# A change to a kernel

A Trainium2 kernel in raw Bass. Each change is traced through the code before it is run; then its result is given, and at the end why.

## The inputs

From the reference program:

~~~python
D_MODEL = 1024
BATCH = 1
SEQ = 256
DEPTH = 2
HEAD_DIM = 64
N_HEADS = 4
BRANCH_WIDTH = N_HEADS * HEAD_DIM
N_BRANCHES = 4
Q_BLOCK = 128
RMS_EPS = 1e-6
DSW_PATTERNS = ((128, 1), (512, 4), (2048, 16))
MLA_Q_RANK = 192
MLA_KV_RANK = 128
MLA_NOPE_DIM = 64
MLA_ROPE_DIM = 32
MLA_V_DIM = 64
ROPE_THETA = 10000.0
NSA_CMP_BLOCK = 32
NSA_CMP_STRIDE = 16
NSA_CMP_HIDDEN = 128
NSA_SEL_BLOCK = 64
NSA_TOP_N = 16
NSA_WINDOW = 512
NSA_KV_DIM = 64
NSA_FORCE_SCORE = 1e9
N_ALIBI_HEADS = 8
D_IN = sum(w for _, w in IN_SPLITS)
N_MIXERS = 2
N_ATTN_LAYERS = (DEPTH + 1) // 2
N_RWKV_LAYERS = DEPTH // 2
DA_HEADS = 8
DA_HEAD_DIM = D_MODEL // (2 * DA_HEADS)
DA_QBLOCK = 128
RMS_EPS_2 = 1e-5
RW_HEAD = 64
RW_HEADS = D_MODEL // RW_HEAD
RW_DECAY_LORA = max(32, int(round(1.8 * D_MODEL ** 0.5 / 32)) * 32)
RW_AAA_LORA = max(32, int(round(1.8 * D_MODEL ** 0.5 / 32)) * 32)
RW_MV_LORA = max(32, int(round(1.3 * D_MODEL ** 0.5 / 32)) * 32)
RW_GN_EPS = 64e-5
MOE_GROUPS = 4
def setup_inputs(seed=0):
    out = dict(first_inputs(seed))
    for name, value in second_inputs(seed + 1).items():
        if name != "x":
            out[name + "_2"] = value
    return out
def setup_inputs(seed=0):
    import zlib
    import numpy as np
    out = dict(_drawn_inputs(seed))
    spreads = {}
    factors = {'mla_q_norm': 7.563,
     'mla_kv_norm': 4.418,
     'nsa_b1': 8.0,
     'nsa_b2': 6.786,
     'b_merge': 8.0,
     'attn_subln_g_2': 6.259,
     'rw_w1_2': 8.0,
     'rw_w2_2': 8.0,
     'rw_a0_2': 5.66,
     'rw_k_k_2': 8.0,
     'rw_k_a_2': 7.034,
     'rw_lnx_g_2': 22.492,
     'rw_lnx_b_2': 24.318,
     'moe_rg_b_2': 8.0,
     'moe_re_b_2': 8.0}
    for name, (base, spread) in spreads.items():
        noise = np.random.default_rng([zlib.crc32(name.encode()), seed]).standard_normal(out[name].shape)
        drawn = base * np.exp(spread * noise) if base else spread * noise
        out[name] = __import__('jax').numpy.asarray(drawn.astype(out[name].dtype))
    for name, factor in factors.items():
        out[name] = (out[name] * factor).astype(out[name].dtype)
    return out
~~~

## The kernel

This version passes the check below. Parts that the changes do not touch are left out, as marked.

~~~python
import math
from contextlib import ExitStack
import numpy as np
import concourse.bass as bass
from concourse import mybir
F = mybir.dt.float32
ALU = mybir.AluOpType
ACT = mybir.ActivationFunctionType
AX = mybir.AxisListType.X
ADD, SUB, MUL, MAX, MIN = ALU.add, ALU.subtract, ALU.mult, ALU.max, ALU.min
P = 128
S = 256
D = 1024
NT = 2
KT = 8
L1 = 2
RING = 4
MORE = 4
SPARE = 1
# ... lines 20 to 22 left out
OWN = 5400
NEG = -1e30
E = 32
# ... lines 26 to 39 left out
        for tt in range(NT):
# ... lines 41 to 43 left out
    per_tile("bc", np.stack([np.where(dist >= 0, -sl_c[h] * dist, NEG) for h in HORD]))
# ... lines 45 to 50 left out
    for tt in range(NT):
# ... lines 52 to 97 left out
    def name(self, name):
        assert not self.known or self.at[name] == self.n, (name, self.at[name], self.n)
        self.at[name] = self.n
# ... lines 101 to 110 left out
    engine = None
# ... lines 112 to 120 left out
class Slots:
# ... lines 122 to 125 left out
        self.next, self.free, self.held, self.late = 0, [()] * len(self.tiles), set(), set()
# ... lines 127 to 134 left out
        old, self.free[i] = self.free[i], free
        self.of[name] = i
        return self.tiles[i], old
    def last(self, name):
# ... lines 139 to 152 left out
def bc(ap, shape):
    return ap.to_broadcast(shape)
def flat(a):
    return a.rearrange("p k s -> p (k s)")
def two(p, w):
    return p.rearrange("p (a n) -> p a n", a=2)[:, :, 0:w]
def u3(a):
    return a.rearrange("p (u n) -> p u n", n=64)
def at_(u):
    return u % 2 * 8 + u // 2
def blk_of(a, c, u):
    return a[64 * c:64 * c + 64, u * 64:(u + 1) * 64]
# ... lines 165 to 173 left out
def memory(nc, T, out, ctx):
# ... lines 175 to 181 left out
    m.dve, m.act, m.pool, m.pe = Done(sem("dve_done")), Done(sem("act_done")), Done(sem("pool_done")), Done(sem("pe_done"))
    m.engines = (m.dve, m.act, m.pool, m.pe)
    m.ps = Slots([ctx.enter_context(nc.psum_tensor(f"ps{i}", [P, 1024], F))[:, :] for i in range(4)])
# ... lines 185 to 195 left out
    m.hb = sb("hb", 2 * D).rearrange("p (t d) -> p t d", t=NT)
    m.hT = sb("hT", 2 * D).rearrange("p (k s) -> p k s", k=KT)
    m.mT = sb("mT", 2 * D).rearrange("p (k s) -> p k s", k=KT)
    m.small, m.small_at, m.small_next = sb("small", 256), {}, 0
    arena = m.arena = sb("arena", 21868)
# ... lines 201 to 206 left out
    tab = m.tab = {}
# ... lines 208 to 211 left out
        tab[k] = m.tcom[:, o:o + tabs[k].shape[1]]
# ... lines 213 to 235 left out
        tab[k] = carve(tabs[k].shape[1])
# ... lines 237 to 247 left out
    f.qT, f.kT = (carve(512).rearrange("p (j s) -> p j s", j=2) for _ in range(2))
# ... lines 249 to 263 left out
    f.rT, f.ksd, f.kwd = carve(256), carve(256), carve(256)
# ... lines 265 to 275 left out
    at[0] = OWN
    d.qT, d.kT = (carve(2048).rearrange("p (h s) -> p h s", h=8) for _ in range(2))
    d.v = carve(2048).rearrange("p (t n) -> p t n", t=NT)
    d.Sb, d.Pb, d.PTb = ([carve(512), carve(1024)] for _ in range(3))
    d.S2, d.P2 = ([carve(512), carve(1024)] for _ in range(2))
    at[0] = 0
    e = m.moe = Memory()
    e.acc = m.mT.rearrange("p k s -> p (k s)").rearrange("p (t d) -> p t d", t=NT)
# ... lines 284 to 293 left out
    e.hid = [m.hb[:, a, :] for a in range(2)]
    e.x2 = m.hb[:, 0, :]
    e.gu2, e.yb2 = [tab["cz0"], tab["cz1"][:, 0:512]], [m.hb[:, 1, 0:512], tab["cz1"][:, 512:1024]]
    own = [m.hb[:, 1, 512 + 256 * i:768 + 256 * i] for i in range(2)] + [carve(256), tab["cz1"][:, 0:256]]
    e.hs2, e.sg2 = ([b.rearrange("p (k a n) -> p k a n", k=4, a=2) for b in own[i::2]] for i in range(2))
# ... lines 299 to 302 left out
    assert at[0] <= OWN
    at[0] = OWN
# ... lines 305 to 315 left out
    r.Lc = big()
# ... lines 317 to 322 left out
    assert at[0] <= OWN
    at[0] = OWN
    r.kT = big()
    r.own = [arena[:, at[0] + 1024 * i:at[0] + 1024 * i + 1024] for i in range(2)]
    r.xx = big()
    r.rT, r.kk, r.aT = (big() for _ in range(3))
    r.vt = carve(2048).rearrange("p (t n) -> p t n", t=NT)
    r.own += [arena[:, at[0] + 1024 * i:at[0] + 1024 * i + 1024] for i in range(4)]
# ... lines 331 to 336 stand in the diff
    return m
def tensor_program(t, m):
    pe, act, dve, pool = m.pe, m.act, m.dve, m.pool
    tab, idn, hT, x = m.tab, m.idn, m.hT, m.x
    ps = m.ps
    ps.restart()
    def mm(lst, name=None):
        for n, (o, l, r, first, last) in enumerate(lst):
            i = t.matmul(o, l, r, start=first, stop=last, skip_group_check=True)
            if n == len(lst) - 1:
                i.then_inc(*pe.one(name))
    def mm_on(lst):
        for o, l, r, first, last in lst:
            t.matmul(o, l, r, start=first, stop=last, skip_group_check=True)
    def mm_to(lst, count, name):
        for n, (o, l, r, first, last) in enumerate(lst):
            i = t.matmul(o, l, r, start=first, stop=last, skip_group_check=True)
            if n == len(lst) - 1:
                i.then_inc(*pe.to(count, name))
    def tr(lst, name=None):
        for n, (o, a, e) in enumerate(lst):
# ... lines 358 to 360 left out
    def tile(name, *free):
        p, old = ps.take(name, *free)
        for engine, done in old:
            t.wait_ge(*engine(done))
        return p
    def proj_T(w, rhs, nk, outs):
        return [(o, w[:, k, c], rhs[:, k, :], k == 0, k == nk - 1) for o, c in outs for k in range(nk)]
    def proj_tok(lhs, w, nk, o, c):
        return [(o[i], lhs[:, k, i * P:(i + 1) * P], w[:, k, c], k == 0, k == nk - 1) for i in range(NT) for k in range(nk)]
    def tile_T(name, src, i):
        p = tile(name, (act, name + " out a"), (dve, name + " out b"))
        tr([(p[:, k * P:(k + 1) * P], src[:, i, k * P:(k + 1) * P], idn) for k in range(KT)], name)
    def head(p, h):
        return p[64 * (h % 2):64 * (h % 2) + 64, S * (h // 2):S * (h // 2) + S]
    def attn(T, score, vals, *ready):
# ... lines 376 to 388 left out
        def values():
            p = tile(f"{T} pv", (dve, f"{T} o"))
            for i in (1, 0):
                t.wait_ge(*act(f"{T} pt{i}"))
            mm([(head(p, h)[:, s * P:S], vals(h, s), m.PT[s][:, HORD.index(h), :], s == 0, s == 1)
                for k in range(2) for s in range(2) for h in (2 * k, 2 * k + 1)], f"{T} pv")
        return scores, turned, values
# ... lines 396 to 400 left out
    def first_layer(l):
        f, L = m.first, f"l{l} "
        qT, kT, v, gates = f.qT, f.kT, f.v, []
# ... lines 404 to 501 left out
        scores, turned, values = attn(L + "a", score_qk(qT, lambda hh, j: kT[64 * hh:64 * hh + 64, j]), place(v),
# ... lines 503 to 548 left out
        scores, turned, values = attn(L + "s", score_qk(f.qTc, lambda hh, j: f.ksd[64 * hh:64 * hh + 64, :]), lambda h, s: f.vs[:, s, :],
# ... lines 550 to 583 left out
        scores, turned, values = attn(L + "w", score_qk(f.qTc, lambda hh, j: f.kwd[64 * hh:64 * hh + 64, :]), lambda h, s: f.vw[:, s, :],
# ... lines 585 to 594 left out
        for s in range(2):
            w = S - s * P
            p = tile(L + f"d z{s}", (dve, L + f"d z{s}"))
            t.wait_ge(*act(L + "d kT"))
# ... lines 599 to 654 left out
        for half in halves:
# ... lines 656 to 674 left out
    def diff_attention():
# ... lines 676 to 690 left out
        def proj_v(half, i, ks=range(KT)):
# ... lines 692 to 711 left out
        def values(g, i):
            n = f"da{g}{i} "
            p = tile(n + "pv", (act, n + "o"))
            t.wait_ge(*act(n + "pt"))
            t.wait_ge(*act(f"da v{g // 2}"))
            lst = []
            for hl in range(2):
                for s in range(i + 1):
                    c, h = hl * (i + 1) + s, 2 * g + hl
                    lst.append((p[:, hl * P:(hl + 1) * P], d.PTb[i][:, c * P:(c + 1) * P], d.v[:, s, h * P:(h + 1) * P], s == 0, s == i))
            mm(lst, n + "pv")
# ... lines 723 to 728 left out
        def out(i, half, halves=range(2)):
            product("da", d.oT, i, range(4 * half, 4 * half + 4), act(f"da oT{i}{half} out a"), dve(f"da oT{i}{half} out b"), halves=halves)
# ... lines 731 to 781 left out
    def moe(l):
# ... lines 783 to 832 left out
        def several(pr, before, R):
# ... lines 834 to 861 left out
            dst = (psum[0][:, 512:1024], psum[1][:, 0:512], psum[1][:, 512:1024])
# ... lines 863 to 1022 left out
        ps.free = [((dve, M + "experts"), (act, M + "experts"))] * 2 + [((dve, M + "end"), (act, M + "experts"))] * 2
# ... lines 1024 to 1030 left out
    def rwkv():
        r = m.rw
        B = blocks(m)
# ... lines 1034 to 1040 left out
        def proj(name, ready, src, halves=range(2)):
# ... lines 1042 to 1062 left out
        mm([o for k in range(KT) for o in ((p[0:64, 0:256], lv[:, k, 0:64], r.xb[:, k, :], k == 0, k == 7),
                                           (p[64:128, 512:768], lv[:, k, 64:128], r.xc[:, k, :], k == 0, k == 7))], "rw wa")
        for half in range(2):
# ... lines 1066 to 1073 left out
        sq3 = flat(r.gt).rearrange("p (k s) -> p k s", k=KT)
# ... lines 1075 to 1099 left out
        t.wait_ge(*dve("rw rk"))
        mm([(p[32 * (k % 4):32 * (k % 4) + 32, 512 * (k // 4):512 * (k // 4) + 256], tab["hnd32"], r.xa[:, k, :], True, True)
            for k in range(KT)], "rw bon")
        def values(half):
            n = f"rw v{half}"
            p = tile(n, (act, n))
            o3 = p.rearrange("p (t n) -> p t n", t=NT)
            t.wait_ge(*m.w.landed(n))
            t.wait_ge(*dve("rw mix2"))
            mm(proj_tok(r.xc, wcols(m.w(n), KT, 512), KT, [o3[:, i, :] for i in range(NT)], slice(0, 512)), n)
        def pair(i, n, lhs, rhs):
            name = f"rw{i} {n}"
            p = tile(name, (dve, name + " out"))
# ... lines 1113 to 1129 stand in the diff
            mm([(blk_of(p, c, u), blk_of(B[i]["Y"], c, u), tab["i64"][64 * c:64 * c + 64, :], True, True) for u in range(16) for c in range(2)], name)
        def tokens(i, n, src):
            name = f"rw{i} {n}"
            p = tile(name, (act, name))
            tr([(p[:, k * P:(k + 1) * P], src[:, k, i * P:(i + 1) * P], idn) for k in range(KT)], name)
# ... lines 1135 to 1174 stand in the diff
        for i in range(NT):
# ... lines 1176 to 1235 stand in the diff
        def oT(i, half):
            name = f"rw oT{i}{half}"
            p = tile(name, (act, name + " out"))
# ... lines 1239 to 1250 stand in the diff
        seen(1, (0, 1))
        for i in range(NT):
            for half in range(2):
                oT(i, half)
                product("rw", r.oT, i, range(4 * half, 4 * half + 4), act(f"rw oT{i}{half} out"))
        join("rw", 1, range(NT))
    t.wait_ge(*pool("zeros"))
    mm([(ps.tiles[3][:, 0:256], m.mT[:, 0, 0:P], m.mT[:, 1, :], True, True) for _ in range(13)], "warm")
# ... lines 1259 to 1262 left out
    rare0 = moe(0)
    rwkv()
    rare1 = moe(1)
    rare0()
    rare1()
def blocks(m):
# ... lines 1269 to 1282 stand in the diff
    pe, act, dve, pool = m.pe, m.act, m.dve, m.pool
    tab, x, ps, sml, vcol, rrow = m.tab, m.x, m.ps, m.sml, m.vcol, m.rrow
    def after_own():
        if dve.n:
            v.wait_ge(*dve.all())
    def tt(o, a, b, op, name=None):
        after_own()
        v.tensor_tensor(o, a, b, op).then_inc(*dve.one(name))
    def ts(o, a, s1, s2, op0, op1, name=None):
        after_own()
        if op1 is None:
            v.tensor_scalar(o, a, s1, None, op0).then_inc(*dve.one(name))
        else:
            v.tensor_scalar(o, a, s1, s2, op0, op1).then_inc(*dve.one(name))
# ... lines 1297 to 1305 left out
    def cp(o, a, name=None):
        after_own()
        v.tensor_copy(o, a).then_inc(*dve.one(name))
# ... lines 1309 to 1311 left out
    def spread(n, a, name):
        st, mv = sml(f"{n} st", 12), sml(f"{n} mv", 2)
        for half in range(2):
# ... lines 1315 to 1317 left out
        v.bn_aggr(mv, st).then_inc(*dve.one())
        ts(mv[:, 1:2], mv[:, 1:2], 1e-5, None, ADD, None, name)
        return mv
    def norm_in(l, i):
# ... lines 1322 to 1328 left out
        v.wait_ge(*act(n + " sq"))
        ts(ss, ss, 1.0 / D, 1e-6, MUL, ADD, n + " ms")
        v.wait_ge(*act(n + " rms"))
        rec(ss, ss)
        ts(m.hb[:, i, :], x[:, i, :], ss, None, MUL, None, n + " scaled")
# ... lines 1334 to 1336 left out
        for k in range(4, KT):
            ts(m.hT[:, k, i * P:(i + 1) * P], p[:, k * P:(k + 1) * P], vcol("norm_g", 8 * l + k), None, MUL, None,
               n + " out b" if k == KT - 1 else None)
    def scores(n, T, p, Sb, SL, scale, bias, guard):
        s_ = Sb[:, 0:4 * SL]
        v.wait_ge(*pe(T + " score" + n))
        stt(s_.rearrange("p (a n) -> p a n", a=2), two(p, 2 * SL), scale, bias.rearrange("p (a n) -> p a n", a=2), MUL, ADD,
# ... lines 1344 to 1360 left out
    def attn(T, was, scale, bias, into):
# ... lines 1362 to 1366 left out
        def summed(gated=None):
            for i in (1, 0):
                normed(str(i), T, P * (i + 1), False, gated and gated(i))
# ... lines 1370 to 1373 left out
    def first_layer(l):
# ... lines 1375 to 1428 left out
        scored, summed, outputs = attn(L + "a", None if l == 0 else "l0 w", 0.125, lambda i: tab[f"ba{i}"], gated_into(0))
# ... lines 1430 to 1434 left out
        v.wait_ge(*act(L + "b sq"))
# ... lines 1436 to 1468 left out
        v.wait_ge(*pe(L + "b rT"))
# ... lines 1470 to 1489 left out
        scored, summed, outputs = attn(L + "s", L + "b", 0.125, lambda i: tab[f"bc{i}"], copied)
# ... lines 1491 to 1529 left out
        scored, summed, outputs = attn(L + "w", L + "n", 0.125, lambda i: tab[f"bc{i}"], added)
# ... lines 1531 to 1572 left out
    def final_norm(i):
# ... lines 1574 to 1577 left out
        v.wait_ge(*act(n + " sq"))
# ... lines 1579 to 1585 left out
    def layer_norm(n, product, rows, i, name):
        st, mv = sml(f"{n} st", 12), sml(f"{n} mv", 2)
# ... lines 1588 to 1593 left out
        def normed():
            after_own()
            v.bn_aggr(mv, st).then_inc(*dve.one())
# ... lines 1597 to 1622 left out
    def diff_attention():
# ... lines 1624 to 1648 left out
        def heads(i, half, a):
            return a[:, i, 512 * half:512 * half + 512].rearrange("p (h n) -> p h n", h=4)
# ... lines 1651 to 1729 left out
    def moe(l):
# ... lines 1731 to 1781 left out
        def several(pr, before, R):
# ... lines 1783 to 1797 left out
            src = (psum[0][:, 512:1024], psum[1][:, 0:512], psum[1][:, 512:1024])
# ... lines 1799 to 1878 left out
        mv = spread(f"{M} 1", acc[:, 1, :], f"{M} var1")
# ... lines 1880 to 1889 left out
        for half in range(2):
# ... lines 1891 to 1895 left out
    def rwkv():
        r = m.rw
        hT, xx, kT, kk, aT, Lc, lw, rT = m.hT, r.xx, r.kT, r.kk, r.aT, r.Lc, r.lw, r.rT
        B = blocks(m)
        def mix(i, dst):
            for k in range(KT):
                if i == 1:
                    if k in (0, 2, 4):
                        v.wait_ge(*act(("rw in0a out", "rw in0 out", "rw in1 out")[k // 2]))
                        ks = slice(k, 8 if k == 4 else k + 2)
                        ts(xx[:, ks, 0:1], hT[:, ks, 0:1], -1.0, None, MUL, None)
                    tt(xx[:, k, 1:S], hT[:, k, 0:S - 1], hT[:, k, 1:S], SUB)
                stt(dst[:, k, :], xx[:, k, :], vcol("mu", 8 * i + k), hT[:, k, :], MUL, ADD, f"rw mix1 {k}" if i == 1 else None)
# ... lines 1909 to 1914 left out
        g_, v_ = flat(r.gt), flat(r.vt)
# ... lines 1916 to 1920 left out
        tt(g_, flat(kk), flat(kk), MUL, "rw kk2")
# ... lines 1922 to 1925 left out
        tt(flat(kT), v_, flat(kT), MUL)
        for k in range(KT):
            after_own()
            v.tensor_tensor_scan(Lc[:, k, :], tab["rst"], lw[:, k, :], 0.0, MUL, ADD).then_inc(*dve.one())
        tt(flat(lw), flat(Lc), flat(lw), SUB, "rw decay")
# ... lines 1931 to 1941 left out
        for k in range(KT):
            stt(r.xa[:, k, :], rT[:, k, :], vcol("rk", k), kT[:, k, :], MUL, MUL, "rw rk" if k == KT - 1 else None)
        v.wait_ge(*act("rw e1"))
        tt(flat(rT), flat(rT), v_, MUL)
        cp(r.pc, ka3.rearrange("p k (c s) -> p k c s", c=4)[:, :, :, 63], "rw pc")
        tt(flat(aT), flat(aT), flat(kk), MUL)
        v.wait_ge(*act("rw e3"))
        tt(flat(kT), flat(kT), flat(r.xb), MUL)
        tt(flat(aT), flat(aT), flat(r.xb), MUL)
        v.wait_ge(*act("rw e2"))
        stt(flat(kk), flat(kk), -1.0, flat(lw), MUL, MUL, "rw kk out")
        v.wait_ge(*pe("rw bon"))
# ... lines 1954 to 2001 stand in the diff
                return bc(a.unsqueeze(2), [P, 8, 64])
            if 0 in parts:
                red(mu, h8, ADD)
                ts(mu, mu, 1.0 / 64, None, MUL, None)
                tt(h8, h8, wide(mu), SUB)
            if 1 not in parts:
                return
            tt(sq, y, y, MUL)
# ... lines 2010 to 2015 left out
            tt(y, y, r.gt[:, i, cols], MUL)
            tt(y, y, r.add[i][:, cols], ADD, n + " normed")
        def decayed(c, src):
            tt(r.S[c + 1].rearrange("p (k n) -> p k n", k=KT), src.rearrange("p (k n) -> p k n", k=KT),
               bc(r.pc[:, :, c:c + 1], [P, KT, 64]), MUL, f"rw S{c + 1}")
        def state(c):
            v.wait_ge(*act(f"rw{c // 2} G"))
            v.wait_ge(*pe(f"rw scan{c}"))
            s_ = r.S[c + 1]
# ... lines 2025 to 2033 stand in the diff
            v.wait_ge(*act(f"rw{i} y0"))
            tt(y4, y4, ps(f"rw{i} y1")[rows].rearrange("p (a k n) -> p a k n", a=2, k=KT), ADD, f"rw{i} y1")
        to_state(0)
        v.wait_ge(*act("rw0 G"))
        decayed(0, B[0]["G"][:, 0:512])
        reads(0)
# ... lines 2040 to 2043 left out
        reads(1)
# ... lines 2045 to 2048 left out
        for half in range(2):
# ... lines 2050 to 2057 left out
def scalar_program(s, m):
    pe, act, dve = m.pe, m.act, m.dve
    T, tab, x, ps, sml, vcol = m.T, m.tab, m.x, m.ps, m.sml, m.vcol
# ... lines 2061 to 2063 left out
    def fn(o, a, f, name=None, bias=None, scale=1.0, acc=None):
        after_own()
        k = {"scale": scale}
        if bias is not None:
            k["bias"] = bias
        if acc is not None:
            k["accum_out"] = acc
        s.activation(o, a, f, **k).then_inc(*act.one(name))
    def cp(o, a, name=None):
        after_own()
        s.activation(o, a, ACT.Copy).then_inc(*act.one(name))
    def norm_in(l, i):
# ... lines 2076 to 2081 left out
        fn(m.hb[:, i, :], x[:, i, :], ACT.Square, n + " sq", acc=ss)
# ... lines 2083 to 2087 left out
        for k in range(4):
            fn(m.hT[:, k, i * P:(i + 1) * P], p[:, k * P:(k + 1) * P], ACT.Copy, n + " out a" if k == 3 else None,
               scale=vcol("norm_g", 8 * l + k))
# ... lines 2091 to 2099 left out
    def first_layer(l):
# ... lines 2101 to 2131 left out
        def turned(T):
            for i in (1, 0):
                s.wait_ge(*pe(f"{T} tr{i}"))
                p4 = ps(f"{T} tr{i}")[:, 0:512 * (i + 1)].rearrange("p (u s n) -> p u s n", u=4, s=i + 1)
                for k in range(i + 1):
                    dst = m.PT[k] if k else m.PT[0][:, :, i * P:(i + 1) * P]
# ... lines 2138 to 2165 left out
        for half in range(2):
# ... lines 2167 to 2213 left out
    def layer_norm(n):
        mv = sml(f"{n} mv", 2)
# ... lines 2216 to 2228 left out
    def diff_attention():
# ... lines 2230 to 2255 left out
        def values(g, i):
            n = f"da{g}{i} "
            s.wait_ge(*pe(n + "pv"))
            cp(d.o[:, i, 2 * g * P:(2 * g + 2) * P], ps(n + "pv")[:, 0:256], n + "o")
# ... lines 2260 to 2308 left out
    def moe(l):
# ... lines 2310 to 2320 left out
        def last(o, a, count, name):
            after_own()
            s.activation(o, a, ACT.Copy).then_inc(*act.to(count, name))
        def several(pr, before, R):
# ... lines 2325 to 2335 left out
            src = (psum[0][:, 512:1024], psum[1][:, 0:512], psum[1][:, 512:1024])
# ... lines 2337 to 2394 left out
        ss, mv, y = sml(f"{M} ss0", 2), sml(f"{M} 1 mv", 2), e.acc[:, 0, :]
# ... lines 2396 to 2408 left out
    def rwkv():
        r = m.rw
        B = blocks(m)
        for half in range(2):
            p4 = ps(f"rw in{half}").rearrange("p (k s) -> p k s", k=4)
            for a in range(2):
                n = f"rw in{half}" + ("a", "")[a]
                s.wait_ge(*pe(n))
                cp(m.hT[:, 4 * half + 2 * a:4 * half + 2 * a + 2, :], p4[:, 2 * a:2 * a + 2, :], n + " out")
        def proj_out(name, dst):
            for half in range(2):
                n = f"rw {name}{half}"
                s.wait_ge(*pe(n))
                cp(dst[:, 4 * half:4 * half + 4, :], ps(n).rearrange("p (k s) -> p k s", k=4), n)
        proj_out("k", r.kT)
# ... lines 2424 to 2428 left out
        for half in range(2):
            for n_, dst, bias in (("lw", r.lw, "w0"), ("aT", r.aT, "a0")):
                n = f"rw {n_}{half}"
                s.wait_ge(*pe(n))
                for c in range(4):
                    fn(dst[:, 4 * half + c, :], ps(n)[:, c * 256:(c + 1) * 256], ACT.Sigmoid, n if c == 3 else None,
                       bias=vcol(bias, 4 * half + c))
        for k in range(KT):
            fn(r.kk[:, k, :], r.kT[:, k, :], ACT.Copy, "rw kk" if k == KT - 1 else None, scale=vcol("kk", k))
        proj_out("r", r.rT)
# ... lines 2439 to 2448 left out
        fn(flat(r.vt), flat(r.Lc), ACT.Exp, "rw e1", scale=dec)
        fn(flat(r.xb), flat(r.Lc), ACT.Exp, "rw e3", scale=-dec)
        fn(flat(r.lw), flat(r.lw), ACT.Exp, "rw e2", scale=dec)
# ... lines 2452 to 2455 left out
        for half in range(2):
            n = f"rw v{half}"
            s.wait_ge(*pe(n))
            cp(r.vt[:, :, 512 * half:512 * half + 512], ps(n).rearrange("p (t n) -> p t n", t=NT), n)
        def out(i, n, dst, mark=" out"):
            s.wait_ge(*pe(f"rw{i} {n}"))
            cp(dst, ps(f"rw{i} {n}"), f"rw{i} {n}{mark}")
        for i in range(NT):
            s.wait_ge(*pe(f"rw{i} sq d"))
# ... lines 2465 to 2486 stand in the diff
            cp(B[i]["G"][:, 0:w], ps(f"rw{i} G")[:, 0:w], f"rw{i} G")
            if i:
                fn(r.mu[1][0:1, 0:1], tab["one"][0:1, 0:1], ACT.Sqrt)
            out(i, "y0", m.hb[:, i, :], "")
        s.wait_ge(*m.pool("rw o1 ready"))
        rows(2)
# ... lines 2493 to 2500 left out
        for i, half in ((0, 0), (0, 1), (1, 0), (1, 1)):
# ... lines 2502 to 2507 left out
    fn(sml("tiny", 1)[0:1], m.mT[0:1, 0, 0:1], ACT.Sqrt)
# ... lines 2509 to 2514 left out
    for done, i, c in (("ln0", 0, slice(0, D)), ("ln1a", 1, slice(0, 512)), ("ln1", 1, slice(512, D))):
# ... lines 2516 to 2518 left out
def gpsimd_program(g, m):
    pe, act, dve, pool = m.pe, m.act, m.dve, m.pool
    def both(o, a, b, op, name=None):
        g.wait_ge(*pool.all())
        g.tensor_tensor(o, a, b, op).then_inc(*pool.one(name))
    g.memset(m.mT[:, 0:2, :], 0.0).then_inc(*pool.one("zeros"))
    g.wait_ge(m.consts_landed, 32)
    for l in range(L1):
        L = f"l{l} "
        (b11, b12), (b21, b22) = [[m.hT[:, 4 * k:4 * k + 4, P * i:P * i + P] for i in range(NT)] for k in range(2)]
# ... lines 2529 to 2553 left out
    for l in range(2):
# ... lines 2555 to 2560 left out
        if l == 0:
            for i in range(NT):
# ... lines 2563 to 2565 left out
                g.tensor_tensor(u3(d["Y"]), u3(d["n"]), bc(m.tab["i64"].unsqueeze(1), [P, 16, 64]), ADD).then_inc(*pool.one(f"rw{i} Y"))
# ... lines 2567 to 2570 left out
            g.wait_ge(*pe("rw1 ktok"))
# ... lines 2572 to 2578 left out
def sync_program(y, m):
    T, pe, act, dve = m.T, m.pe, m.act, m.dve
    ring, count, free = list(m.ring) + m.moe.lent + m.extra, [0] * (RING + MORE + SPARE), [None] * (RING + MORE + SPARE)
    order = list(range(RING))
    def slot(name, freed):
# ... lines 2584 to 2588 left out
        free[k] = ((pe, freed),)
# ... lines 2590 to 2592 left out
    def cols(name, ap, c0, w, freed, kt=KT):
# ... lines 2594 to 2597 left out
    def pieces(name, freed, *parts):
        k = slot(name, freed)
        for dst, src in parts:
            count[k] += 1
            y.dma_start(dst(ring[k]), src).then_inc(m.w.sems[k], 16)
        landing(k, name)
    def first_tables():
        n = 0
        for dst, src in ((m.row, T["rows"]), (m.tfirst, T["tfirst"]), (m.tab["cz0"], T["cz0"]), (m.tab["cz1"], T["cz1"]),
                         (m.rw36, T["wr"])):
            y.dma_start(dst, src).then_inc(m.first_landed, 16)
# ... lines 2609 to 2612 left out
    for l in range(L1):
# ... lines 2614 to 2630 left out
        cols(L + "in2", win, 1024, 352, L + "b c")
        cols(L + "in0", win, 0, 512, L + "a qk")
# ... lines 2633 to 2635 left out
        cols(L + "in3", win, 1376, 512, L + "c q")
        merge_gate()
        cols(L + "in4", win, 1888, 396, L + "c v")
# ... lines 2639 to 2642 left out
        cols(L + "in5", win, 2284, 512, L + "c gate")
        cols(L + "in6", win, 2796, 512, L + "d v")
        cols(L + "in7", win, 3308, 256, L + "d gate")
# ... lines 2646 to 2652 left out
        for half in range(2):
            cols(L + f"wout{half}", T["w_out"][l], 512 * half, 512, L + "out1")
    wq = T["attn_w_qkv_2"][0]
    for name, c0 in (("v0", 2048), ("q0", 0), ("k0", 1024), ("q1", 512), ("k1", 1536), ("v1", 2560)):
        cols("da " + name, wq, c0, 512, "da " + name)
    for half in range(2):
        cols(f"da wo{half}", T["attn_w_o_2"][0], 512 * half, 512, "da out0")
    def experts(l, ready, late=()):
        if l == 0:
            free[RING + MORE] = ((pe, "l1 gate15 p3"),)
        M = f"moe{l} "
        for k in range(MORE):
            free[RING + k] = ready[k]
        order[2:2] = [RING + k for k in range(MORE) if k not in late]
        order.extend(RING + k for k in late)
        order[0:0] = [RING + MORE + k for k in range(SPARE)]
        for pr in range(E // 2):
            N = M + f"{pr} "
            for q in range(4):
                cols(N + f"gu{q}", T["moe_w_gu_2"][l, pr], 2 * D * q, 2 * D, N + f"gu{q}", 2)
            for q in range(2):
                cols(N + f"dn{q}", T["moe_w_down_2"][l, pr], 2 * D * q, 2 * D, N + f"dn{q}", 2)
        order[:] = [k for k in order if k < RING]
# ... lines 2676 to 2678 left out
    for half in range(2):
        cols(f"rw k{half}", wr[1], 512 * half, 512, f"rw k{half}")
    cols("rw lora1", T["lora1"], 0, 288, "rw g")
    pieces("rw lora2", "rw gt1", (lambda s: s[:, 0:1024], T["lora2"]), (lambda s: s[:, 1024:2048], T["rw_g2_2"][0, 0:128]),
           *[((lambda j: lambda s: s[32 * j:32 * j + 32, 2048:3072])(j), T["rw_g2_2"][0, 128:160]) for j in range(4)])
    for half in range(2):
        cols(f"rw r{half}", wr[0], 512 * half, 512, f"rw r{half}")
    for half in range(2):
        cols(f"rw v{half}", wr[2], 512 * half, 512, f"rw v{half}")
    m.spare = [order.pop(0) for _ in range(2)]
    for k in m.spare:
        free[k] = ((pe, "rw bulk"),)
        order.append(k)
# ... lines 2692 to 2698 stand in the diff
    landing(k, "rw wo1")
    over = ((pe, "rw1 y1"), (dve, "rw S3"), (act, "rw1 y0"), (m.pool, "rw o1 ready"))
    end = ((pe, "rw end"), (act, "rw end"), (dve, "rw end"))
    experts(1, (end, over, over, over), (0,))
def program(nc, T, out):
# ... lines 2704 to 2730 left out
_VECS = (("norm_g", 16), ("qn", 4), ("kvn", 2), ("nb1", 4), ("nb2", 2), ("bm", 64), ("mu", 48), ("w0", 8), ("a0", 8),
         ("kk", 8), ("ka", 8), ("rk", 8), ("subln", 1))
# ... lines 2733 to 2746 left out
def packed(a, widths):
    lead, (k, n) = a.shape[:-2], a.shape[-2:]
# ... lines 2749 to 2755 left out
def layout(i):
# ... lines 2757 to 2788 left out
    order = np.concatenate([np.arange(1888, 2080), np.arange(2144, 2208), np.arange(2080, 2144), np.arange(2208, 2284)])
# ... lines 2790 to 2814 left out
~~~

## The check

Each version is built for the chip and then run in the instruction-level simulator with its race detector on. The run must end, and the outputs must be finite and agree with the reference within bounds. A version can fail by a data race, a semaphore race, a deadlock, NaN or inf, wrong values, a read of memory that it has not written, or a refusal by the build. The simulator fills memory that was never written with NaN and refuses most reads of bytes that still belong to an earlier tile.

## Change 1, to the kernel above

~~~diff
--- before.py
+++ after.py
@@ -331,6 +331,8 @@
     r.xa, r.lw = (big() for _ in range(2))
     r.xb, r.xc = m.mT, m.hb.rearrange("p t d -> p (t d)").rearrange("p (k s) -> p k s", k=KT)
     r.bT, r.aa = r.aT, r.kk
+    r.ra = arena[:, OWN + 4096:OWN + 8192].rearrange("p (t k s) -> p t k s", t=2, k=KT)
+    r.rb_btok = [arena[:, o:o + 2048].rearrange("p (t x) -> p t x", t=2) for o in (OWN + 2048, OWN + 13312)]
     r.add = [flat(r.kT)[:, 1024 * i:1024 * i + 1024] for i in range(NT)]
     r.oT = r.Lc
     r.S = [None, r.st.rearrange("p k n -> p (k n)"), tab["cz1"][:, 0:512], tab["cz1"][:, 512:1024]]
@@ -1113,17 +1115,32 @@
             mm([(blk_of(p, c, 8 * a + k), lhs[64 * a:64 * a + 64, k, i * P + 64 * c:i * P + 64 * c + 64],
                  rhs[64 * a:64 * a + 64, k, i * P + 64 * c:i * P + 64 * c + 64], True, True)
                 for k in range(KT) for c in range(2) for a in range(2)], name)
-        def quads(i, n, lhs, rhs, out, order=None):
+        def with_both(i, n, lhs):
             name = f"rw{i} {n}"
-            p = tile(name, (out, name + " out"))
-            lat, rat, oat = order or (lambda u: u,) * 3
-            mm([(blk_of(p, c, oat(u)), blk_of(lhs, c, lat(u)), blk_of(rhs, c, rat(u)), True, True)
+            p = [tile(f"{name}{a}", (dve, f"{name}{a} out")) for a in range(2)]
+            mm([(p[a][64 * c:64 * c + 64, P * k:P * k + P], lhs[64 * a:64 * a + 64, k, i * P + 64 * c:i * P + 64 * c + 64],
+                 r.ra[64 * a:64 * a + 64, :, k, i * P + 64 * c:i * P + 64 * c + 64], True, True)
+                for k in range(KT) for c in range(2) for a in range(2)], name)
+        def quads(i, n, lhs, rhs, *free):
+            name = f"rw{i} {n}"
+            p = tile(name, *free)
+            mm([(blk_of(p, c, u), blk_of(lhs, c, u), blk_of(rhs, c, u), True, True) for u in range(16) for c in range(2)], name)
+        def step(n, rhs):
+            for i in range(NT):
+                name = f"rw{i} {n}"
+                t.wait_ge(*dve(f"rw{i} {({'R1': 'inv1', 'P1': 'R3'}.get(n) or n[0] + str(int(n[1]) - 1))} out"))
+                if n[1] == "1":
+                    t.wait_ge(*act(f"rw{i} {'pw1' if n[0] == 'R' else 'Q'} out"))
+                    t.wait_ge(*dve(f"rw{i} {'pw1' if n[0] == 'R' else 'Q'} other"))
+                p = tile(name, (dve, name + " out"))
+                mm([(p[:, 64 * b:64 * b + 64], B[i]["P"][:, P * b:P * b + P], B[i][rhs][:, 64 * b:64 * b + 64], True, True)
+                    for b in range(16)], name)
+        def values_of_keys(i):
+            name = f"rw{i} mv"
+            p = tile(name, (act, name + " out"))
+            t.wait_ge(*dve(f"rw{i} ak"))
+            mm([(blk_of(p, c, u), blk_of(B[i]["ak"], c, at_(u)), blk_of(r.vt[:, i, :], c, u), True, True)
                 for u in range(16) for c in range(2)], name)
-        def summed(left, n, step):
-            for i in range(NT):
-                if step > 1:
-                    t.wait_ge(*dve(f"rw{i} {n}{step - 1} out"))
-                quads(i, f"{n}{step}", B[i][left], B[i]["X" if step > 1 else "Y"], dve)
         def turned(i, n):
             name = f"rw{i} {n}"
             p = tile(name, (act, name + " out"))
@@ -1135,40 +1152,32 @@
         values(0)
         t.wait_ge(*dve("rw kk out"))
         for i in range(NT):
-            pair(i, "N", r.bT, r.aa)
+            with_both(i, "N", r.bT)
             pair(i, "D", r.aa, r.bT)
-        values(1)
+            if i == 0:
+                values(1)
         p = tile("rw bonT", (dve, "rw bonT"))
         t.wait_ge(*dve("rw bon"))
         tr([(p[:, (2 * i + f) * P:(2 * i + f + 1) * P], r.xx[:, 4 + f, i * P:(i + 1) * P], idn) for i in range(NT) for f in range(2)], "rw bonT")
         for i in range(NT):
             t.wait_ge(*dve(f"rw{i} D out"))
-            quads(i, "sq n", B[i]["d"], B[i]["n"], act)
-            quads(i, "sq d", B[i]["n"], B[i]["d"], act)
-        for i in range(NT):
-            pair(i, "ak", r.kT, r.aa)
+            quads(i, "sq n", B[i]["d"], B[i]["n"], (act, f"rw{i} sq n out"))
+            quads(i, "sq d", B[i]["n"], B[i]["d"], (act, f"rw{i} sq d out"))
+        with_both(0, "K", r.kT)
         for i in range(NT):
             t.wait_ge(*act(f"rw{i} sq d out"))
             t.wait_ge(*pool(f"rw{i} Y"))
-            quads(i, "inv1", B[i]["d"], B[i]["Y"], dve)
-            quads(i, "pw1", B[i]["n"], B[i]["d"], act)
+            quads(i, "inv1", B[i]["d"], B[i]["Y"], (dve, f"rw{i} inv1 out"))
+            quads(i, "pw1", B[i]["n"], B[i]["d"], (act, f"rw{i} pw1 out"), (dve, f"rw{i} pw1 other"))
         t.wait_ge(*act("rw v1"))
-        for i in range(NT):
-            t.wait_ge(*dve(f"rw{i} ak out"))
-            quads(i, "mv", B[i]["ak"], r.vt[:, i, :], act, (at_, lambda u: u, lambda u: u))
-        for i in range(NT):
-            t.wait_ge(*act(f"rw{i} pw1 out"))
-            t.wait_ge(*dve(f"rw{i} inv1 out"))
-        summed("d", "R", 1)
-        for i in range(NT):
-            pair(i, "rb", r.bT, r.rT)
-        summed("d", "R", 2)
-        for i in range(NT):
-            pair(i, "rk", r.kT, r.rT)
-        summed("d", "R", 3)
-        for i in range(NT):
-            t.wait_ge(*act(f"rw{i} mv out"))
-            tokens(i, "ktok", r.kT)
+        values_of_keys(0)
+        step("R1", "Y")
+        with_both(1, "K", r.kT)
+        step("R2", "X")
+        values_of_keys(1)
+        step("R3", "X")
+        t.wait_ge(*act("rw0 mv out"))
+        tokens(0, "ktok", r.kT)
         for i in range(NT):
             t.wait_ge(*dve(f"rw{i} R3 out"))
             turned(i, "X0")
@@ -1176,60 +1185,58 @@
             tokens(i, "atok", r.aa)
         for i in range(NT):
             t.wait_ge(*act(f"rw{i} X0 out"))
-            quads(i, "Q", B[i]["Dm"], B[i]["X"], act)
-        for i in range(NT):
-            t.wait_ge(*act(f"rw{i} Q out"))
-        summed("n", "P", 1)
-        for i in range(NT):
-            tokens(i, "btok", r.bT)
-        summed("n", "P", 2)
-        summed("n", "P", 3)
+            quads(i, "Q", B[i]["Dm"], B[i]["X"], (act, f"rw{i} Q out"), (dve, f"rw{i} Q other"))
+        t.wait_ge(*act("rw1 mv out"))
+        tokens(1, "ktok", r.kT)
+        step("P1", "Y")
+        tokens(0, "btok", r.bT)
+        step("P2", "X")
+        tokens(1, "btok", r.bT)
+        step("P3", "X")
         for i in range(NT):
             t.wait_ge(*dve(f"rw{i} P3 out"))
-            t.wait_ge(*act(f"rw{i} btok"))
-            quads(i, "U", B[i]["Y"], B[i]["mv"], act, (at_, lambda u: u, lambda u: u))
-            name = f"rw{i} W"
-            p = tile(name, (dve, name))
-            mm([(blk_of(p, c, u), blk_of(B[i]["Y"], c, at_(u)), blk_of(B[i]["atok"], c, u), True, True)
-                for u in range(16) for c in range(2)], name)
+            t.wait_ge(*act(f"rw{i} atok"))
+            for j in range(2):
+                name = f"rw{i} UW{j}"
+                p = tile(name, (act, f"rw{i} U{j}"), (dve, f"rw{i} W{j}"))
+                mm([(p[64 * c:64 * c + 64, P * (u % 8):P * (u % 8) + P], blk_of(B[i]["Y"], c, at_(u)),
+                     B[i]["mv atok"][64 * c:64 * c + 64, u], True, True) for u in range(8 * j, 8 * j + 8) for c in range(2)], name)
         def onto(u, c):
             return slice(64 * (u % 2), 64 * (u % 2) + 64), slice(512 * c + 64 * (u // 2), 512 * c + 64 * (u // 2) + 64)
         def gained(i):
             d = B[i]
             uc = [(u, c) for u in range(16) for c in range(2 - i)]
-            name = f"rw{i} H"
-            p = tile(name, (dve, name))
-            t.wait_ge(*dve(name[:-1] + "W"))
-            mm([(p[onto(u, c)], blk_of(d["W"], c, u), blk_of(d["btok"], c, u), True, True) for u, c in uc], name)
+            p = [tile(f"rw{i} RH{c}", (dve, f"rw{i} R{c}")) for c in range(2)]
+            t.wait_ge(*dve(f"rw{i} W1"))
+            t.wait_ge(*act(f"rw{i} btok"))
+            for n, c in ((c + 1, c) for c in range(2)):
+                w = 64 if i and c else P
+                mm([(p[c][64 * (u % 2):64 * (u % 2) + 64, P * (u // 2):P * (u // 2) + w], blk_of(d["W"], c, u),
+                     d["rb btok"][64 * c:64 * c + 64, 0:w // 64, 64 * u:64 * u + 64], True, True) for u in range(16)], f"rw{i} RH{c}")
             name = f"rw{i} G"
             p = tile(name, (act, name))
-            t.wait_ge(*act(f"rw{i} U out"))
+            t.wait_ge(*act(f"rw{i} U1"))
             mm([(p[onto(u, c)], blk_of(d["ktok"], c, u), blk_of(r.vt[:, i, :], c, u), u < 2, False) for u, c in uc])
             mm([(p[onto(u, c)], blk_of(d["btok"], c, u), blk_of(d["U"], c, u), False, True) for u, c in uc], name)
-        def reads(i):
-            name = f"rw{i} R"
-            p = tile(name, (dve, name))
-            mm([(p[onto(u, c)], blk_of(B[i]["W"], c, u), blk_of(B[i]["rb"], c, at_(u)), True, True)
-                for u in range(16) for c in range(2)], name)
         def chunk_own(i):
             name, d = f"rw{i} y0", B[i]
             p = tile(name, (act, name))
             mm([(blk_of(p, c, u), blk_of(d["rk"], c, at_(u)), blk_of(r.vt[:, i, :], c, u), u % 8 == 0, False)
                 for u in range(16) for c in range(2)])
-            mm([(blk_of(p, c, u), blk_of(d["rb"], c, at_(u)), blk_of(d["U"], c, u), False, True)
+            mm([(blk_of(p, c, u), blk_of(d["rb"], c, u), blk_of(d["U"], c, u), False, True)
                 for u in range(16) for c in range(2)], name)
         def scan(c):
             name = f"rw scan{c}"
             p = tile(name, (dve, f"rw S{c + 1}"))
             t.wait_ge(*dve(f"rw S{c}"))
-            t.wait_ge(*dve(f"rw{c // 2} H"))
+            t.wait_ge(*dve(f"rw{c // 2} H{c % 2}"))
             h = B[c // 2]["H"][:, 512 * (c % 2):512 * (c % 2) + 512]
             mm([(blk_of(p, a, k), blk_of(h, a, k), blk_of(r.S[c], a, k), True, True) for k in range(KT) for a in range(2)], name)
         def seen(i, chunks):
             name = f"rw{i} y1"
             p = tile(name, (dve, name))
-            t.wait_ge(*dve(f"rw{i} R"))
             for c in chunks:
+                t.wait_ge(*dve(f"rw{i} R{c}"))
                 t.wait_ge(*dve(f"rw S{2 * i + c}"))
             mm([(blk_of(p, c, 8 * a + k), r.rT[64 * a:64 * a + 64, k, i * P + 64 * c:i * P + 64 * c + 64],
                  blk_of(r.S[2 * i + c], a, k), True, True) for k in range(KT) for c in chunks for a in range(2)], name)
@@ -1239,12 +1246,10 @@
             t.wait_ge(*dve(f"rw o{i}{half} normed"))
             tr([(p[:, k * P:(k + 1) * P], m.hb[:, i, (4 * half + k) * P:(4 * half + k + 1) * P], idn) for k in range(4)], name)
         gained(0)
-        reads(0)
         chunk_own(0)
         seen(0, (1,))
         gained(1)
         scan(1)
-        reads(1)
         scan(2)
         chunk_own(1)
         pe.name("rw bulk")
@@ -1269,14 +1274,15 @@
     r, B = m.rw, []
     for i in range(NT):
         slot = m.ring[m.spare[i]]
-        d = {"P": slot[:, 0:2048], "rb": slot[:, 2048:3072], "rk": slot[:, 3072:4096], "Q": flat(m.mT if i else r.Lc),
-             "Nm": flat(m.hT)[:, 1024 * i:1024 * i + 1024], "Dm": r.own[3 * i], "E": r.own[3 * i + 1], "ak": r.own[3 * i + 2],
-             "mv": m.hb[:, i, :]}
-        for pair, names in (("P", "nY"), ("Q", "dX")):
+        d = {"P": slot[:, 0:2048], "Dm": slot[:, 2048:3072], "rk": slot[:, 3072:4096], "Q": flat(m.mT if i else r.Lc),
+             "rb": r.own[3 * i], "btok": r.own[3 * i + 1], "ak": r.own[3 * i + 2], "rb btok": r.rb_btok[i],
+             "mv atok": (flat(m.hT) if i else m.hb.rearrange("p t d -> p (t d)")).rearrange("p (u t n) -> p u t n", u=16, t=2)}
+        for pair, names in (("P", "nd"), ("Q", "YX")):
             for k in range(2):
                 d[names[k]] = d[pair][:, 1024 * k:1024 * k + 1024]
-        d["U"], d["W"], d["H"], d["G"] = d["n"], d["d"], d["E"], d["X"]
-        d["atok"], d["btok"], d["ktok"] = d["Nm"], d["Dm"], d["ak"]
+        d["full"] = d["P"].rearrange("p (b c n) -> p b c n", b=16, c=2)
+        d["U"], d["W"], d["H"], d["G"] = d["n"], d["d"], d["Dm"], d["X"]
+        d["ktok"] = d["ak"]
         B.append(d)
     return B
 def vector_program(v, m):
@@ -1954,48 +1960,70 @@
         cp(xx[:, 4:6, :], two(ps("rw bon"), 256), "rw bon")
         def mask(k):
             return bc(tab[k].unsqueeze(1), [P, 16, 64])
-        def masked(i, n, *outs):
-            v.wait_ge(*pe(f"rw{i} {n}"))
-            for dst, key in outs:
-                tt(u3(B[i][dst]), u3(ps(f"rw{i} {n}")), mask(key), MUL, f"rw{i} {dst}")
-            dve.name(f"rw{i} {n} out")
+        def half_of(i, n, a, t_):
+            return ps(f"rw{i} {n}{a}").rearrange("p (k t n) -> p t k n", k=KT, t=2)[:, t_]
+        def masked(dst, src, key, name=None):
+            tt(dst, src, bc(tab[key].unsqueeze(1), [P, dst.shape[1], 64]), MUL, name)
+        def heads(dst, a):
+            return u3(dst)[:, 8 * a:8 * a + 8]
+        def inverse_starts(i):
+            d = B[i]
+            rb = d["rb"].rearrange("p (k a n) -> p a k n", k=KT, a=2)
+            v.wait_ge(*pe(f"rw{i} N"))
+            for a in range(2):
+                masked(heads(d["n"], a), half_of(i, "N", a, 1), "m16", f"rw{i} n" if a else None)
+            v.wait_ge(*pe(f"rw{i} D"))
+            masked(u3(d["d"]), u3(ps(f"rw{i} D")), "n16", f"rw{i} D out")
+            for a in range(2):
+                masked(heads(d["Dm"], a), half_of(i, "N", a, 1), "mof")
+                masked(rb[:, a], half_of(i, "N", a, 0), "mle", f"rw{i} N{a} out")
+        def keys_read(i):
+            d = B[i]
+            v.wait_ge(*pe(f"rw{i} K"))
+            for a in range(2):
+                masked(heads(d["ak"], a), half_of(i, "K", a, 1), "mlt", f"rw{i} ak" if a else None)
+                masked(heads(d["rk"], a), half_of(i, "K", a, 0), "mle", f"rw{i} K{a} out")
         def add(i, n, dst):
             v.wait_ge(*pe(f"rw{i} {n}"))
             tt(B[i][dst], B[i]["Y"], ps(f"rw{i} {n}"), ADD, f"rw{i} {n} out")
-        def summed(n, step):
+        def other_half(i, n):
+            v.wait_ge(*pe(f"rw{i} {n}"))
+            ts(B[i]["full"][:, :, 1], u3(ps(f"rw{i} {n}")), tab["hnd"][:, 1:2], None, MUL, None, f"rw{i} {n} other")
+        def step(n, dst):
             for i in range(NT):
-                add(i, f"{n}{step}", "X" if step < 3 else "Y")
-        for i in range(NT):
-            masked(i, "N", ("n", "m16"), ("Dm", "mof"))
-            masked(i, "D", ("d", "n16"))
+                add(i, n, dst)
+        for i in range(NT):
+            inverse_starts(i)
         v.wait_ge(*pe("rw bonT"))
         cp(r.bon.rearrange("p t (f q c) -> p (t f) q c", f=2, q=4),
            ps("rw bonT")[:, 0:512].rearrange("p (g q n) -> p g q n", g=4, q=4)[:, :, :, 0:2], "rw bonT")
-        for i in range(NT):
-            masked(i, "ak", ("ak", "mlt"))
+        keys_read(0)
         for i in range(NT):
             v.wait_ge(*pool(f"rw{i} Y"))
             add(i, "inv1", "Y")
-        summed("R", 1)
-        for i in range(NT):
-            masked(i, "rb", ("rb", "mle"))
-        summed("R", 2)
-        for i in range(NT):
-            masked(i, "rk", ("rk", "mle"))
-        summed("R", 3)
-        for i in range(NT):
-            v.wait_ge(*pe(f"rw{i} Q"))
-        for step in (1, 2, 3):
-            summed("P", step)
-        for i in range(NT):
-            v.wait_ge(*pe(f"rw{i} W"))
-            cp(B[i]["W"], ps(f"rw{i} W"), f"rw{i} W")
+            other_half(i, "pw1")
+        step("R1", "X")
+        keys_read(1)
+        step("R2", "X")
+        step("R3", "Y")
+        for i in range(NT):
+            other_half(i, "Q")
+        step("P1", "X")
+        step("P2", "X")
+        step("P3", "Y")
+        for i in range(NT):
+            for j in range(2):
+                v.wait_ge(*pe(f"rw{i} UW{j}"))
+                cp(u3(B[i]["W"])[:, 8 * j:8 * j + 8], ps(f"rw{i} UW{j}").rearrange("p (u t n) -> p u t n", u=8, t=2)[:, :, 1], f"rw{i} W{j}")
+        def read_or_gained(i, c, t_):
+            return ps(f"rw{i} RH{c}").rearrange("p (k t n) -> p t k n", k=KT, t=2)[:, t_]
         def to_state(i):
-            v.wait_ge(*pe(f"rw{i} H"))
-            tt(u3(B[i]["H"]), u3(ps(f"rw{i} H")), mask("i64"), ADD, f"rw{i} H")
+            for c in range(2 - i):
+                v.wait_ge(*pe(f"rw{i} RH{c}"))
+                tt(u3(B[i]["H"])[:, 8 * c:8 * c + 8], read_or_gained(i, c, 1), bc(tab["i64"].unsqueeze(1), [P, KT, 64]), ADD, f"rw{i} H{c}")
         def norm(i, half, parts=(0, 1)):
             cols, heads = slice(512 * half, 512 * half + 512), slice(8 * half, 8 * half + 8)
-            y, sq, n = m.hb[:, i, cols], B[0]["Dm"][:, cols], f"rw o{i}{half}"
+            y, sq, n = m.hb[:, i, cols], B[0]["btok"][:, cols], f"rw o{i}{half}"
             h8, s8 = (a.rearrange("p (h n) -> p h n", h=8) for a in (y, sq))
             mu, va = r.mu[i][:, heads], r.va[i][:, heads]
             def wide(a):
@@ -2025,9 +2053,10 @@
             tt(s_, ps(f"rw scan{c}")[:, 0:512], B[c // 2]["G"][:, 512 * (c % 2):512 * (c % 2) + 512], ADD)
             decayed(c, s_)
         def reads(i):
-            v.wait_ge(*pe(f"rw{i} R"))
-            rt = rT[:, :, i * P:(i + 1) * P].rearrange("p k (c n) -> p c k n", c=2)
-            tt(rt, rt, ps(f"rw{i} R").rearrange("p (c k n) -> p c k n", c=2, k=KT), ADD, f"rw{i} R")
+            for c in range(2):
+                v.wait_ge(*pe(f"rw{i} RH{c}"))
+                rt = rT[:, :, i * P + 64 * c:i * P + 64 * c + 64]
+                tt(rt, rt, read_or_gained(i, c, 0), ADD, f"rw{i} R{c}")
         def seen(i, rows):
             y4 = m.hb[rows, i, :].rearrange("p (k a n) -> p a k n", k=KT, a=2)
             v.wait_ge(*pe(f"rw{i} y1"))
@@ -2465,22 +2494,29 @@
             s.wait_ge(*m.pool(f"rw{i} Y"))
             out(i, "sq n", B[i]["n"])
             out(i, "sq d", B[i]["d"])
-        for i in range(NT):
-            out(i, "pw1", B[i]["d"])
-        for i in range(NT):
-            out(i, "mv", B[i]["mv"])
-        for i in range(NT):
-            out(i, "ktok", B[i]["ktok"], "")
+        def first_half(i, n):
+            s.wait_ge(*pe(f"rw{i} {n}"))
+            fn(B[i]["full"][:, :, 0], u3(ps(f"rw{i} {n}")), ACT.Copy, f"rw{i} {n} out", scale=m.tab["hnd"][:, 0:1])
+        for i in range(NT):
+            first_half(i, "pw1")
+        for i in range(NT):
+            s.wait_ge(*pe(f"rw{i} mv"))
+            cp(B[i]["mv atok"][:, :, 0], u3(ps(f"rw{i} mv")), f"rw{i} mv out")
+        out(0, "ktok", B[0]["ktok"], "")
         for i in range(NT):
             out(i, "X0", B[i]["X"])
         for i in range(NT):
-            out(i, "atok", B[i]["atok"], "")
-        for i in range(NT):
-            out(i, "Q", B[i]["n"])
+            s.wait_ge(*pe(f"rw{i} atok"))
+            cp(B[i]["mv atok"][:, :, 1], u3(ps(f"rw{i} atok")), f"rw{i} atok")
+        for i in range(NT):
+            first_half(i, "Q")
+        out(1, "ktok", B[1]["ktok"], "")
         for i in range(NT):
             out(i, "btok", B[i]["btok"], "")
         for i in range(NT):
-            out(i, "U", B[i]["U"])
+            for j in range(2):
+                s.wait_ge(*pe(f"rw{i} UW{j}"))
+                cp(u3(B[i]["U"])[:, 8 * j:8 * j + 8], ps(f"rw{i} UW{j}").rearrange("p (u t n) -> p u t n", u=8, t=2)[:, :, 0], f"rw{i} U{j}")
         for i in range(NT):
             s.wait_ge(*pe(f"rw{i} G"))
             w = 1024 >> i
@@ -2692,7 +2728,7 @@
     y.wait_ge(*pe("rw1 D"))
     cols("rw wo0", T["rw_w_o_2"][0], 0, 512, "rw out1")
     k = slot("rw wo1", "rw out1")
-    for q, step in enumerate(("rw1 ak", "rw1 mv", "rw1 rb", "rw1 rk")):
+    for q, step in enumerate(("rw0 K", "rw0 mv", "rw1 K", "rw1 mv")):
         y.wait_ge(*pe(step))
         count[k] += 1
         y.dma_start(ring[k][:, 1024 * q:1024 * q + 1024], T["rw_w_o_2"][0][:, 4096 + 1024 * q:5120 + 1024 * q]).then_inc(m.w.sems[k], 16)
~~~

### Trace

1. Hunks in order.
   - `memory`: `r.ra` views `rT` and `kk`; `r.rb_btok` pairs `own` slices.
   - Tensor: `with_both` replaces several `pair` calls; `step` uses a 128-wide `P`; `UW{j}` merges U and W; `RH{c}` merges R and H; `rb` is read in natural head order.
   - `blocks`: `n`,`d` share the ring slot, `Y`,`X` share `Q`; `Dm`, `rb`, `btok`, `mv atok` move.
   - Vector: `inverse_starts`, `keys_read`, `other_half`, split W, H and R; `sq` becomes `btok`.
   - Scalar: `first_half`, strided copies for mv, atok and U.
   - Sync: `wo1` is paced by `rw0 K`, `rw0 mv`, `rw1 K`, `rw1 mv`.

2. Arena offsets after OWN: `kT` 0, `xx` 2048 (with `own[0]` 2048, `own[1]` 3072), `rT` 4096, `kk` 6144, `aT` 8192, `vt` 10240, `own[2..5]` 12288, 13312, 14336, 15360. `r.ra` at 4096..8192 has t=0 for `rT` and t=1 for `kk`, which is `aa`. For i=0, `rb` is 2048 and `btok` 3072, matching `rb_btok[0]`. For i=1 they are 13312 and 14336, matching the second view. The end, 5400+16384=21784, is below 21868.

3. Early overwrites. Does `rb[0]` or `btok[0]` damage `xx[:, 4:6]`, which holds "rw bon"? Those columns are 3072..3584, inside `btok[0]` only. ACT writes `btok[0]` after `pe("rw0 btok")`, and `bonT` transposes are earlier on PE, where matmuls complete in program order. `rb[1]` lies on `xa`; DVE first does `v.wait_ge(*pe("rw bon"))`, so its reader is finished.

4. `Y` now starts `Lc` (i=0) or `mT` (i=1), first written by GpSimd from `n`. The "rw{i} n" name survives; the pool's own wait is in a left-out line. DVE's last use of `xb` and its `act("rw e3")`, `act("rw e2")` waits precede `n`, so ordering through `n` covers both buffers.

5. Layout of N. Tile `N{a}` receives [64,128] blocks at `P*k`, from rhs [64,2,64]. `half_of(..., a, 1)` gives kk products and `a, 0` gives rT products. `n`, `Dm`, `ak`, `rk` use `heads(dst, a)`, position 8a+k, which is `at_(u)`. `rb` uses "(k a n)", position 2k+a, and both readers use plain `u`. The last DVE read of `N{a}` carries "N{a} out", the tile's release. For K, "ak" precedes "K{a} out".

6. Block-diagonal P. `full[:, :, 0]` is scaled by `hnd[:,0:1]` and `full[:, :, 1]` by `hnd[:,1:2]`. If these are the half indicators, lhs block b is diagonal by chunk and `step` reproduces the two 64-row products. The table's definition is left out; `bonT` keeping two columns of `hnd32` is only consistent with it. Can either write hit `n` or `d` while PE reads them? Both engines wait for `pe(pw1)`; `inv1` is earlier on PE. The earlier "sq" copies wait for `sq d` and for pool Y. R1 waits for "pw1 out" and "pw1 other", P1 for "Q out" and "Q other".

7. `step` waits: R1 on "inv1 out", R2 on "R1 out", R3 on "R2 out", P1 on "R3 out", P3 on "P2 out". The eager default "R0" is only an unused string. R3 and P3 write `Y` after their own PE product; X0 reads Y after "R3 out" and Q reads X after "X0 out". P1's DVE write of X follows PE Q.

8. PSUM rotation. Taking four slots cyclically (the body of `take` is left out): v0=0, N0=1, N1=2, D=3, v1=0, N'=1,2, D'=3, bonT=0, sq=1,2,3,0, K=1,2, inv1=3, pw1=0, inv1'=1, pw1'=2, mv0=3, R1=0,1, K'=2,3, R2=0,1, mv1=2, R3=3,0. K' needs both pw1' readers and mv0, neither waiting for K'. mv1 waits for `keys_read(1)`, which DVE performs before R2. Then ktok0=1, X0=2,3, atok=0,1, Q=2,3, ktok1=0, P1=1,2, btok0=3, P2=0,1, btok1=2, P3=3,0, UW=1,2,3,0. ACT's order mv0, mv1, ktok0, X0, atok, Q, ktok1, btok matches PE, so no cycle appears.

9. mv and atok. i=0 uses all of `hb`, formerly `xc`; its last PE reader, v1, precedes mv0. i=1 uses `hT`, already the home of both atoks. UW waits for "atok", and ACT issued "mv out" earlier with own-completion waits. U and W overwrite `n` and `d` after P3; UW reads only `Y` and `mv atok`. `y0` overwrites `hb` after UW on PE. `ktok` overwrites `ak` after mv of the same i. The pool's wait on "rw1 ktok" still follows the last PE read of `kT`.

10. RH. `p[c]` holds columns `P*(u//2)`, R at t=0 and H at t=1. For i=1, c=1 the width is 64, and DVE reads only t=0 since `to_state` uses `range(2 - i)`. Rows come from c alone, so one tile never mixes row tiles. Releases name R{c}; `to_state(0)` is before `reads(0)`. The position of `to_state(1)` is in left-out lines. `seen` waits for each R{c}, and `scan` for the matching H.

11. Ring slots. H, W and U now live in the spare slots. "rw bulk" is named after scan(2) and `chunk_own(1)`, hence after every PE read of them. DVE's H writes are awaited by scans (H0 of i=0 precedes H1 on DVE). `sq` at OWN+3072 stays in the first 4096 columns; the exact lent ranges are hidden, though releasing slot 0 by `end` fits. `wo1` waits follow PE order.

12. Does sharing a PSUM tile between readers race? `first_half` and `other_half` both read all 1024 columns of pw1 and Q, unordered; U and W read interleaved columns of UW. The Trainium skill's PSUM page says ScalarE and VectorE reads of one bank and quadrant at once collide on silicon. The old `norm_in` split ACT and DVE at column 512, by bank. There is no byte conflict, since both are reads and release waits for both, so an ordinary race detector has no write to pair. Whether this simulator raises bank collisions for two reads is not shown. This remains the one live hazard.

13. Weighing. Layout, names, waits and buffer lifetimes close on the printed lines. The riskiest new overwrite, `full` over live `n` and `d`, is closed by `pe(pw1)` and the paired waits in `step`. A pass is the likelier forecast; a reported bank conflict at pw1 would come first otherwise.

Verdict before the run: it passes the check (chance of passing: 74 in 100).

### Result

The version failed with a data race.

~~~text
PsumBankConflict: PSUM bank conflict (core 0): DVE READ(ps2) and the earlier Activation READ(ps2) both use PSUM bank 4, partitions 0-31, and nothing orders them: the earlier instruction is Activation instruction #477 and engine DVE is only synchronized with Activation instructions through #476.
Prior Instruction I-3676 : ACT Activation wait:S[act_done]>=644 out=[dt.float32@ring0_set:[[4096, 128], [128, 16], [1, 64]]] in=[dt.float32@ps2_set:[[1024, 128], [1, 1024]], 0, dt.float32@tcom_set+576:[[1414, 128], [1, 1]], 0] func=ActivationFunctionType.Copy  update:S[act_done]++1
Current Instruction I-35838 : DVE TensorScalarPtr wait:S[dve_done]>=1260 out=[dt.float32@ring0_set+64:[[4096, 128], [128, 16], [1, 64]]] in=[dt.float32@ps2_set:[[1024, 128], [1, 1024]], dt.float32@tcom_set+577:[[1414, 128], [1, 1]]] op0=AluOpType.mult reverse0=False op1=AluOpType.bypass reverse1=False apply_transpose=False is_tensor_scalar_addr=False is_scalar_tensor_tensor=False is_tensor_tensor_scan=False negate_second_output=False  update:S[dve_done]++1
~~~

## Trying a fix

Step 12 found it: Activation #477, which likely reads `rw0 pw1` in ps2, and the DVE read share bank 4; DVE is synchronized only through #476. `Q` and both `UW{j}` tiles repeat the slip. DVE must wait for ACT's matching read, which never needs the later DVE one.

~~~diff
--- before.py
+++ after.py
@@ -1989,4 +1989,5 @@
         def other_half(i, n):
             v.wait_ge(*pe(f"rw{i} {n}"))
+            v.wait_ge(*act(f"rw{i} {n} out"))
             ts(B[i]["full"][:, :, 1], u3(ps(f"rw{i} {n}")), tab["hnd"][:, 1:2], None, MUL, None, f"rw{i} {n} other")
         def step(n, dst):
@@ -2015,4 +2016,5 @@
             for j in range(2):
                 v.wait_ge(*pe(f"rw{i} UW{j}"))
+                v.wait_ge(*act(f"rw{i} U{j}"))
                 cp(u3(B[i]["W"])[:, 8 * j:8 * j + 8], ps(f"rw{i} UW{j}").rearrange("p (u t n) -> p u t n", u=8, t=2)[:, :, 1], f"rw{i} W{j}")
         def read_or_gained(i, c, t_):
~~~

Each shared tile is now read by ACT first and by DVE only after the named completion, so pw1, Q and UW are all ordered. The new risk is a cycle: ACT reaches pw1 after the sq copies, Q after X0 and atok, and U after btok, and each of these needs only earlier DVE work. A second fault in the later scans or hidden lines could still show; the printed order there looks consistent. Chance of passing: 82 in 100.

The patched version passed the check.

The pass confirms that the added waits order the reads which the check paired. The patched version was not run on a chip. The patch cures the fault and keeps the merged tiles, but gives up the overlap of the ACT and DVE reads in `pw1`, `Q` and `UW{j}`. The hunk for `UW{j}` was not tested alone. Naming `rw0 pw1` as the tile rests on the left-out body of `take`.

## Why change 1 failed

The Trainium skill's PSUM page gives the rule: ScalarE and VectorE may not access one bank and 32-partition quadrant at once, reads against reads included. Before the change, ACT alone read "pw1" and "Q", and U and W had separate tiles. On a chip, overlapping reads were measured to raise `PSUM_COLLISION`, mostly with wrong data.

The trace in hindsight. Step 12 reached the exact pair, at pw1, Q and UW, and kept it as "the one live hazard", but discounted it: "an ordinary race detector has no write to pair". That assumed a detector of byte conflicts, while the run reported two reads of one bank as a data race. The chip rule cited in the same step already covers two reads, and so does the `norm_in` split at column 512, which the new evacuations do not follow.

Step 13 then forecast a pass, although it named a bank conflict at pw1 as the alternative. Steps 6 and 13 are right that `pe(pw1)` protects `n` and `d` from being overwritten while TensorE reads them. That wait orders both engines after TensorE but not against each other, so it does not answer the hazard of step 12.

Step 8's cyclic slots start from an assumed v0=0. The message names a slot but no tile, so it does not confirm that starting point. Counted from it, `rw0 pw1` lies in slot 0 and not in ps2. If the tile is `rw0 pw1`, as the try takes it to be, the slot numbers of step 8 are shifted by two, while the order of reuse stays the same.

Two small statements of the trace are wrong, and the fault does not depend on them. In step 5, "ak" precedes only "K1 out": `keys_read` gives the name `rw{i} ak` in its second turn, after "K0 out". In step 7 there is no eager default: `or` builds the second name only when `.get(n)` finds nothing, so "R0" is never built.

To carry over. When a change makes two of TensorE, ScalarE and VectorE use one PSUM tile, compare their accesses by 2 KiB bank and quadrant. Without an order between them, two accesses to one bank and quadrant are a conflict, even if both are reads and share no written byte.
